# A change to a kernel

A Trainium2 kernel in raw Bass. Each change is traced through the code before it is run; then its result is given, and at the end why.

## The inputs

From the reference program:

~~~python
D_MODEL = 1024
BATCH = 1
SEQ = 512
DEPTH = 1
EPS = 1e-6
NEG_INF = -1e30
DN_HEADS = 4
DN_DK = 128
DN_DV = 128
DN_KEY_W = DN_HEADS * DN_DK
DN_VAL_W = DN_HEADS * DN_DV
DN_CONV = 4
DN_CHUNK = 64
N_DIR = 2
DA_GROUPS = ((128, 1), (512, 4), (2048, 16))
DA_HEADS = 4
DA_HD = 128
DA_W = len(DA_GROUPS) * DA_HEADS * DA_HD
RP_BUCKETS = 32
RP_MAX_DIST = 1024
PEER_HEADS = 8
PEER_NKEYS = 128
PEER_QDIM = 256
PEER_TOPK = 16
PEER_EXPERTS = PEER_NKEYS * PEER_NKEYS
PEER_TOKEN_BLOCK = 128
IN_WIDTHS = (DN_KEY_W, DN_KEY_W, DN_VAL_W, DN_VAL_W, N_DIR * DN_HEADS, N_DIR * DN_HEADS,
             DA_W, DA_W, DA_W, D_MODEL, D_MODEL)
DEPTH_2 = 2
GRID_W = 64
CTX_LEN = 256
HEAD_DIM = 64
GLA_HEADS = 4
NA_HEADS = 6
SWA_HEADS = 6
SWA_KV_HEADS = 2
GLA_W = GLA_HEADS * HEAD_DIM
NA_W = NA_HEADS * HEAD_DIM
SWA_W = SWA_HEADS * HEAD_DIM
SWA_KV_W = SWA_KV_HEADS * HEAD_DIM
MIX_WIDTH = GLA_W + NA_W + SWA_W
GLA_RANK = 16
GLA_TAU = 16.0
GLA_CHUNK = 64
NA_KH = 8
NA_KW = 16
def setup_inputs(seed=0):
    out = dict(first_inputs(seed))
    for name, value in second_inputs(seed + 1).items():
        if name != "x":
            out[name + "_2"] = value
    return out
def setup_inputs(seed=0):
    import zlib
    import numpy as np
    out = dict(_drawn_inputs(seed))
    spreads = {}
    factors = {'dn_out_norm': 3.353,
     'rel_bias': 2.728,
     'norm_final': 2.684,
     'norm_mix_2': 3.917,
     'norm_ffn_2': 2.669,
     'gla_wa2_f_2': 2.932,
     'gla_wa2_b_2': 2.67,
     'gla_norm_2': 7.765,
     'na_rpb_2': 8.0,
     'swa_sink_2': 8.0}
    for name, (base, spread) in spreads.items():
        noise = np.random.default_rng([zlib.crc32(name.encode()), seed]).standard_normal(out[name].shape)
        drawn = base * np.exp(spread * noise) if base else spread * noise
        out[name] = jnp.asarray(drawn.astype(out[name].dtype))
    for name, factor in factors.items():
        out[name] = (out[name] * factor).astype(out[name].dtype)
    return out
~~~

## The kernel

This version passes the check below. Parts that the changes do not touch are left out, as marked.

~~~python
import numpy as np
import concourse.bass as bass
from concourse import mybir
F32 = mybir.dt.float32
F32R = mybir.dt.float32r
U8 = mybir.dt.uint8
U32 = mybir.dt.uint32
I32 = mybir.dt.int32
ALU = mybir.AluOpType
ACT = mybir.ActivationFunctionType
AX = mybir.AxisListType
T = 512
# ... lines 13 to 51 left out
    def wait_ge(self, flag, *key):
        if self.tally.counting:
            return
        n = self.tally.value[flag, key]
        if self.passed.get(flag, 0) < n:
            self.x.wait_ge(self.tally.sem(flag), n)
            self.passed[flag] = n
# ... lines 59 to 77 left out
    def matmul(self, out, w, rhs, **k):
        n = width(rhs)
        self.spent += max(n / 2400 + 0.013, 0.058) if rhs.dtype == F32R else max(n * 0.00174, 0.11)
        return self
# ... lines 82 to 114 left out
class Weave:
    def __init__(self, do, seats):
        self.do, self.seats, self.order, self.placed = do, seats, [], set()
# ... lines 118 to 183 left out
    def pump(self):
        self.later, due = [x for x in self.later if x[0] > self.now()], [x for x in self.later if x[0] <= self.now()]
        for _, piece in due:
# ... lines 187 to 190 left out
    def flush(self):
        later, self.later = self.later, []
        for _, piece in later:
# ... lines 194 to 210 left out
    def __init__(self, kind, key, slab, n, groups, ring, lo="vector"):
        self.kind, self.key, self.slab, self.n, self.groups, self.ring, self.lo = kind, key, slab, n, groups, ring, lo
# ... lines 213 to 227 left out
def mixed(main, other):
    out, n = [], 0
    for i, u in enumerate(main):
# ... lines 231 to 234 left out
def coupled(main, halves):
    out, n, blocks = [], 0, len(halves) // 2
    for i, u in enumerate(main):
        upto = -(-blocks * (i + 1) // len(main))
        out += halves[2 * n:2 * upto] + [u]
        n = upto
    return out
def program(nc, io):
# ... lines 243 to 246 left out
    psum = nc.alloc_psum_tensor("ps", [128, 8, 512], F32)
    bank = [psum[:, i, :] for i in range(8)]
# ... lines 249 to 275 left out
    freed, turn, at = {}, {}, {}
# ... lines 277 to 324 left out
    def unit_tensor(t, i):
# ... lines 326 to 331 left out
        parts = [[gi] for gi in range(len(u.groups))] if u.each else [range(len(u.groups))]
        for part in parts:
            for gi in part:
# ... lines 335 to 339 left out
                for k, p in enumerate(grp.pairs):
# ... lines 341 to 349 left out
            for gi in part:
                grp = u.groups[gi]
                o = held(("out", u.kind, grp.out))[:, 0:u.n]
                for k, p in enumerate(grp.pairs):
# ... lines 354 to 361 left out
        two = [i0, i0 + 1]
# ... lines 363 to 399 left out
    def square_scalar(a, nm, use, c, x_sig, before=None, gain=1.0):
# ... lines 401 to 410 left out
    def sum_gpsimd(g, nm, use, c, before=None):
# ... lines 412 to 426 left out
    def root_scalar(a, nm, use, before=None, eps=EPS):
# ... lines 428 to 434 left out
    class Apply:
        def __init__(self, name, nm, use, pairs, gain, shift=None, late=(), once=False, before=None, eps=EPS, tap=None,
# ... lines 437 to 439 left out
            self.pairs = [Pair(p.hi, p.lo, ("apply_a", name, "hi", c), self.lower_sig(c), p.plain) for c, p in enumerate(pairs)]
        def lower_sig(self, c):
            return ("apply_g" if self.once and c < 3 else "apply_v", self.name, "lo", c)
        def scalar(self, a):
# ... lines 444 to 447 left out
            for c, p in enumerate(self.pairs):
# ... lines 449 to 472 left out
        def vector(self, v):
# ... lines 474 to 476 left out
            for c, p in enumerate(self.pairs):
# ... lines 478 to 569 left out
    msb = [sb(f"msb{i}", kb, [512]) for i, kb in enumerate((DA + 34, DA + 36, WK + 94, 134, 158, 199))]
    mod_at = {(0, 0): 6, (0, 1): 7, (0, 2): 6, (1, 0): 7, (1, 1): 6, (1, 2): 7}
    mod_seen = {}
    def mod_tensor(t, i):
        l, r, k, half = spine[i].key
        if k == 0 and half == 0:
# ... lines 576 to 578 left out
        for j in (2 * half, 2 * half + 1):
# ... lines 580 to 801 left out
    slot = [[sb(f"ch{d}_{i}", WK + 40 + 16 * d + 2 * i, [T]) for i in range(8)] for d in range(2)]
    half = [slice(0, 64), slice(64, 128)]
    def chain(d):
        B0, B1, B2, B3, B4, B5, B6, S = slot[d]
# ... lines 806 to 808 left out
        r1, r2 = half[d], half[1 - d]
# ... lines 810 to 818 left out
        def tensor(t):
            for step, n in enumerate(numbers):
# ... lines 821 to 848 left out
                for i in range(1, len(LEVELS)):
# ... lines 850 to 852 left out
                    for h in range(4):
                        for r in half:
# ... lines 855 to 860 left out
                    for h in range(4):
                        for r in half:
# ... lines 863 to 865 left out
                    for h in range(4):
                        for r in half:
# ... lines 868 to 921 left out
        def scalar(a):
            for step, n in enumerate(numbers):
# ... lines 924 to 964 left out
        def vector(v):
            for step, n in enumerate(numbers):
# ... lines 967 to 994 left out
                for r in half:
                    v.x.copy_predicated(X[r], over(lvl[r, d, 0]), heads(B1[:])[r, :, r]).then_inc(
                        *v.gives(cw, *(("x", step, 0) if r is half[1] else ("x0", step))))
                v.wait_ge(ca, "nlt", step)
                for r in half:
                    v.x.copy_predicated(Y[r], over(lvl[r, 1 - d, 0]), heads(B2[:])[r, :, r]).then_inc(
                        *v.gives(cw, *(("y", step, 0) if r is half[1] else ("y0", step))))
# ... lines 1002 to 1016 left out
                for r in half:
                    v.x.tensor_copy(heads(B5[:])[r, :, r], Y[r]).then_inc(*v.gives(cw, "diagonal", step, 0 if r is half[0] else 1))
# ... lines 1019 to 1028 left out
                begun = v.state.setdefault("chunks begun", set())
# ... lines 1030 to 1047 left out
        def gpsimd(g):
            for step, n in enumerate(numbers):
# ... lines 1050 to 1272 left out
    of = [sb(f"of{i}", WK + 66 - 4 * i, [T]) for i in range(2)]
# ... lines 1274 to 1350 left out
    def merge_vector(v, i, phase):
        o = spine[i].key
        c1, c2 = gate_buffer("dn", o), gate_buffer("da", o)
        if phase == 0:
# ... lines 1355 to 1357 left out
            v.x.tensor_tensor(c1[:], held(("out", "merge", (o, 0))), c1[:], ALU.mult).then_inc(*v.gives("merge_v", "dn", o))
            v.x.tensor_tensor(c2[:], held(("out", "merge", (o, 1))), c2[:], ALU.mult).then_inc(*v.gives("merge_v", "da", o))
            v.wait_ge("merge_v", "da", o)
            v.x.tensor_tensor(c1[:], c1[:], c2[:], ALU.add).then_inc(*v.gives("merge_v", "sum", o))
        else:
            v.wait_ge("merge_a", o)
            v.x.tensor_tensor(mg_lo[:, o], c1[:], mg_hi[:, o].bitcast(F32), ALU.subtract).then_inc(*v.gives("merge_v", "lo", o))
# ... lines 1365 to 1381 left out
    sums = {}
# ... lines 1383 to 1448 left out
    class Mixer:
# ... lines 1450 to 1496 left out
        def buf(self, key, shape, dt=F32, off=0.0, name=None):
            if key not in self.lay:
                return None
            return sb(f"{self.name}_{name or key}", self.base + self.lay[key] + off, shape, dt)
# ... lines 1501 to 1548 left out
    def gla(m):
        name, NT, NCH, n, full = m.name, m.NT, m.NCH, m.n, m.full
        groups = [(c0, p) for c0 in range(0, NCH, 4) for p in range(2)]
# ... lines 1552 to 1562 left out
        def tensor(t):
# ... lines 1564 to 1572 left out
            for d in range(2):
# ... lines 1574 to 1594 left out
                for c0, p in groups:
                    b = take(t, m.ring, (name, "cs", d, c0, p), ("gla_v", name, "cs", d, c0, p))
                    t.wait_ge("gla_a", name, "kt", d, 1)
                    t.wait_ge("gla_v", name, "gv", 1)
                    for x in range(2):
                        k = (c0 + 2 * x + p) // 2
# ... lines 1601 to 1604 left out
                    ins.then_inc(*t.gives("gla_t", name, "cs", d, c0, p))
                    yield 0.9 if (c0, p) != groups[-1] else 2.0
# ... lines 1607 to 1613 left out
                for k, c in enumerate(chunks(d)):
# ... lines 1615 to 1656 left out
        def scalar(a):
            for i in range(2):
                yield
            for d in range(2):
# ... lines 1661 to 1694 left out
                for _ in groups:
# ... lines 1696 to 1720 left out
        def vector(v):
# ... lines 1722 to 1726 left out
            for d in range(2):
# ... lines 1728 to 1759 left out
                for c0, p in groups:
                    v.wait_ge("gla_t", name, "cs", d, c0, p)
                    v.x.tensor_tensor(m.Sen[:, c0 + p:c0 + p + 3:2],
                                      held((name, "cs", d, c0, p)).rearrange("p (x i f) -> p x i f", x=2, i=2),
                                      m.bmask.unsqueeze(1).unsqueeze(1).broadcast_to([128, 2, 2, 128]), ALU.mult).then_inc(
                        *v.gives("gla_v", name, "cs", d, c0, p))
                    if (c0, p) != groups[-1]:
# ... lines 1767 to 1769 left out
                for k, c in enumerate(chunks(d)):
# ... lines 1771 to 1806 left out
        def gpsimd(g):
            for i in range(2):
                yield
            for d in range(2):
# ... lines 1811 to 1821 left out
                for _ in groups:
# ... lines 1823 to 1843 left out
                b = take(t, "ctx", (name, "turn", i), ("store_v", name, i))
                t.wait_ge(*(m.there("nv", i) if i < 3 else m.there("sv")))
                src = m.nvT[:, i] if i < 3 else m.svT[:]
                for n in range(2):
                    ins = t.x.transpose(b[:, 128 * n:128 * n + 128], src[:, 128 * n:128 * n + 128], ident)
                ins.then_inc(*t.gives("store_t", name, i))
                if i < 3:
                    yield 0.5
        def vector(v):
            for i in range(4):
                v.wait_ge("store_t", name, i)
                v.x.tensor_copy(m.r_nv[:, :, 128 * i:128 * i + 128] if i < 3 else m.r_sv,
                                held((name, "turn", i))[:, 0:256].rearrange("p (n f) -> p n f", n=2)).then_inc(
                    *v.gives("store_v", name, i))
                if i < 3:
                    yield
        def sync(y):
            for i in range(3):
                yield
            y.wait_ge("store_v", name, 3)
            for i in range(3):
                y.wait_ge(*m.there("nk", i))
            y.wait_ge(*m.there("sk"))
            y.wait_ge("gla_g", name, "final", 1)
            y.x.dma_start(res_dram[m.l], m.res[:]).then_inc(*y.landing("res_out", m.l))
        return {"tensor": tensor, "vector": vector, "sync": sync}
    class Item:
        def __init__(self, m, out, tile, n, cuts, vals, bias=None, sink=None):
            self.m, self.out, self.tile, self.n, self.cuts, self.vals, self.bias, self.sink = m, out, tile, n, cuts, vals, bias, sink
            self.key = (m.name, out, tile)
            self.count = -(-n // 256)
            self.half = [slice(n * p, n * p + n) for p in range(2)]
    class Lane:
        def __init__(self, m, items, S, x, groups, table=None, free=()):
            self.name, self.m, self.items, self.S, self.groups, self.table, self.free = f"{m.name}{items}{x}", m, items, S, groups, table, free
            st = sb(f"{m.name}_st{x}", (8.5 if m.lat else 8.75) + (x + 1) / 32, [8])
            self.least, self.sums, self.root, self.es = [st[:, 2 * j:2 * j + 2] for j in range(4)]
            self.x = x
    lists, assigned, group_of, busy, free_at, attended = {}, {}, {}, set(), {}, {}
    col = [slice(p, p + 1) for p in range(2)]
    def laying(t):
        return t is plan.seats["tensor"]
    def next_item(e, lane):
        k = e.state[lane.name] = e.state.get(lane.name, -1) + 1
        if laying(e):
            left = lists[lane.m.name, lane.items]
            for j in (k, k + 1):
                if (lane.name, j) not in assigned:
                    assigned[lane.name, j] = left.pop(0) if left else None
        return assigned[lane.name, k]
    def pick(t, lane, step, it):
        def left():
            return [g[:it.count] for g in lane.groups if not busy & set(g[:it.count])]
        if laying(t):
            while not left():
                yield Until(left)
            group_of[step, it.key] = min(left(), key=lambda g: max(free_at.get(b, 0.0) for b in g))
    def banks_of(step, it):
        g = group_of[step, it.key]
        return psum[:, g[0]:g[0] + len(g), :].rearrange("p a b -> p (a b)")
    def note(t, step, it, taken, after=0.0):
        if laying(t):
            for b in group_of[step, it.key]:
                (busy.add if taken else busy.discard)(b)
                free_at[b] = plan.now() + after
    def turned(it, k):
        return ("attend_a" if k % 2 == 0 else "attend_v", it.key, "turned", k)
    def cells(it, k):
        return slice(512 * k, min(512 * k + 512, 2 * it.n))
    def attend(lane):
        S, m = lane.S, lane.m
        def tensor(t):
            while it := next_item(t, lane):
                n = it.n
                yield When(("operands", m.name, it.out))
                if out_event(it):
                    yield When(out_event(it))
                yield from pick(t, lane, "scores", it)
                for b in group_of["scores", it.key]:
                    hold(t, b, ("attend_v", it.key, "least", 1) if it.bias is not None else ("attend_a", it.key, "exp", 1))
# ... lines 1924 to 1938 stand in the diff
                yield 4.0
                yield from pick(t, lane, "turn", it)
                note(t, "turn", it, True)
                sp = banks_of("turn", it)
                for b in group_of["turn", it.key]:
                    hold(t, b, ("attend_v", it.key, "out"))
                for k in range(it.count):
                    t.wait_ge("attend_v", it.key, "weights")
                    if cells(it, k).stop > n:
                        t.wait_ge("attend_a", it.key, "weights")
                    for b in range(4 * k, cells(it, k).stop // 128):
                        ins = t.x.transpose(sp[:, 128 * b:128 * b + 128], S[:, 128 * b:128 * b + 128], ident)
                    ins.then_inc(*t.gives("attend_t", it.key, "turn", k))
                yield 1.0
                values_tensor(t, it)
                for k in range(it.count):
                    t.wait_ge(*turned(it, k))
                for j in range(n // 128):
                    for p in range(2):
                        ins = t.x.matmul(sp[hs[p], 0:128], it.vals[p][j], S[:, n * p + 128 * j:n * p + 128 * j + 128],
                                         start=j == 0, stop=j == n // 128 - 1)
                ins.then_inc(*t.gives("attend_t", it.key, "out"))
                note(t, "turn", it, False, 0.6)
                if laying(t):
                    attended[it.m.name, it.out] = attended.get((it.m.name, it.out), 0) + 1
                    if attended[it.m.name, it.out] == m.NT:
                        yield Mark(("attended", m.name, it.out))
                yield 0.2
        def scalar(a):
            while it := next_item(a, lane):
                if it.count == 1:
                    yield
                sp = banks_of("scores", it)
                for f in lane.free:
                    a.wait_ge(*f)
                for p in range(2):
                    a.wait_ge("attend_v", it.key, "least", p)
                    a.x.activation(S[:, it.half[p]], (sp if it.bias is None else S)[:, it.half[p]], ACT.Exp,
                                   bias=lane.least[:, col[p]], scale=-1.0, accum_out=lane.sums[:, col[p]]).then_inc(
                        *a.gives("attend_a", it.key, "exp", p))
                if it.sink is not None:
                    a.wait_ge("attend_v", it.key, "below")
                    a.x.activation(lane.es, lane.es, ACT.Exp, bias=0.0, scale=1.0).then_inc(*a.gives("attend_a", it.key, "sink"))
                a.wait_ge("attend_v", it.key, "root", 1)
                a.x.activation(S[:, it.half[1]], S[:, it.half[1]], ACT.Copy, bias=0.0, scale=lane.root[:, col[1]]).then_inc(
                    *a.gives("attend_a", it.key, "weights"))
                yield
                sp = banks_of("turn", it)
                for k in range(0, it.count, 2):
                    a.wait_ge("attend_t", it.key, "turn", k)
                    a.x.activation(S[:, cells(it, k)], sp[:, cells(it, k)], ACT.Copy, bias=0.0, scale=1.0).then_inc(
                        *a.gives(*turned(it, k)))
                yield
                yield
        def vector(v):
            while it := next_item(v, lane):
                if it.count == 1:
                    yield
                sp = banks_of("scores", it)
                for f in lane.free:
                    v.wait_ge(*f)
                v.wait_ge("masks_v", "nsink")
                if it.bias is not None:
                    if lane.table is not None:
                        v.wait_ge(f"table{lane.x}", it.key)
                        v.wait_ge("table_g", lane.name)
                    else:
                        v.wait_ge("swm", m.l)
                    for p in range(2):
                        v.wait_ge("attend_t", it.key, "half" if p == 0 and it.n == 512 else "scores")
                        v.x.tensor_tensor_reduce(S[:, it.half[p]], sp[:, it.half[p]],
                                                 it.bias[p] if lane.table is None else lane.table[:, 256 * p:256 * p + 512], -1.0,
                                                 3e38 if it.sink is None else it.sink[:, col[p]], ALU.add, ALU.min,
                                                 lane.least[:, col[p]]).then_inc(*v.gives("attend_v", it.key, "least", p))
                else:
                    v.wait_ge("attend_t", it.key, "scores")
                    v.x.tensor_reduce(lane.least, sp[:, 0:2 * it.n].rearrange("p (h k) -> p h k", h=2), AX.X, ALU.min).then_inc(
                        *v.gives("attend_v", it.key, "own"))
                    v.wait_ge("attend_v", it.key, "own")
                    if it.sink is not None:
# ... lines 2019 to 2029 left out
                for p in range(2):
                    v.wait_ge("attend_a", it.key, "exp", p)
                    v.x.reciprocal(lane.root[:, col[p]], lane.sums[:, col[p]]).then_inc(*v.gives("attend_v", it.key, "root", p))
                    if p == 0:
                        v.wait_ge("attend_v", it.key, "root", 0)
                        v.x.tensor_scalar(S[:, it.half[0]], S[:, it.half[0]], lane.root[:, col[0]], None, ALU.mult).then_inc(
                            *v.gives("attend_v", it.key, "weights"))
                yield
                sp = banks_of("turn", it)
                for k in range(1, it.count, 2):
                    v.wait_ge("attend_t", it.key, "turn", k)
                    v.x.tensor_copy(S[:, cells(it, k)], sp[:, cells(it, k)]).then_inc(*v.gives(*turned(it, k)))
                yield
                v.wait_ge("attend_t", it.key, "out")
                out_idle(v, it)
                v.x.tensor_copy(out_of[m.name, it.out][:, 128 * it.tile:128 * it.tile + 128], sp[:, 0:128]).then_inc(
# ... lines 2046 to 2131 left out
    def ctx_items(m):
        out_o = [sb(f"{m.name}_o{x}", m.base + m.lay["nvT"] + x, [m.n]) for x in range(3)]
        items = []
        for i in range(6):
            out_of[m.name, i] = out_o[i % 3][:]
            for n in range(m.NT):
                tile, cuts, vals = slice(128 * n, 128 * n + 128), [], []
                for p in range(2):
                    h = 2 * i + p
                    q, k = (m.nq[hs[p], i, tile], m.r_nk[hs[p], i]) if i < 3 else (m.sq[hs[p], i - 3, tile], m.r_sk[hs[p], :])
                    cuts.append([(256 * p, 256 * p + 256, [(q, k)])])
                    vals.append([m.r_nv[:, x, 64 * h:64 * h + 64] if i < 3 else m.r_sv[:, x, 64 * p:64 * p + 64] for x in range(2)])
                items.append(Item(m, i, n, 256, cuts, vals, None, None if i < 3 else nsink[:, 6 * m.l + i - 3:6 * m.l + i + 1:3]))
# ... lines 2145 to 2147 left out
    def lat_buffers(m):
        def at_(name, kb, shape, dt=F32R):
            return sb(f"{m.name}_{name}", m.base + kb, shape, dt)
        m.nvtok, m.svtok = at_("nvtok", 0, [4, 2, 3, 128], F32), at_("svtok", 84, [4, 128], F32)
        m.slots = [[at_(f"{a}{x}", kb, shape) for a, kb, shape in zip(("nqd", "nql", "nks", "rks"), kbs, ([2, T], [T], [2, T], [2, 256]))]
                   for x, kbs in enumerate(((26, 20, 30, 54), (34, 42, 38, 44)))]
        outs = [sb(f"{m.name}_o{x}", m.base + kb, [T])[:] for x, kb in enumerate((96, 68, 70, 72))]
        for i in range(6):
            out_of[m.name, i] = outs[i % 4]
        m.sqs = [at_(f"sqs{i}", kb, [2, T]) for i, kb in enumerate((56, 62, 74))]
        m.skd, m.skl, m.rskl, m.swm = [sb(f"{m.name}_{a}", kb, shape, dt) for a, kb, shape, dt in
# ... lines 2159 to 2162 left out
    def near_items(m):
        items = []
        for i in range(3):
            nqd, nql, nks, rks = m.slots[i % 2]
            for n in range(m.NT):
                c0, tile, cuts, vals = min(max(16 * n - 8, 0), 32), slice(128 * n, 128 * n + 128), [], []
                for p in range(2):
                    h, o = 2 * i + p, 512 * p
                    kw = nks[:, p].rearrange("p (x w) -> p x w", x=2)[:, :, 4 * c0:4 * c0 + 128]
# ... lines 2172 to 2176 left out
                    cuts.append([(o + 256 * x, o + 256 * x + 256, both[x][0]) for x in range(2)])
                    vals.append(both[0][1] + both[1][1])
                items.append(Item(m, i, n, 512, cuts, vals, io["na_bias"][m.l, 2 * i:2 * i + 2, n].rearrange("h p w -> p h w")))
        return items
    def window_items(m):
        items = []
        for i in range(3):
            for n in range(m.NT):
                lo, hi = max(n - 1, 0), min(n + 2, 4)
                w, tile, cuts, vals, bias = 128 * (hi - lo), slice(128 * n, 128 * n + 128), [], [], []
                for p in range(2):
# ... lines 2188 to 2190 left out
                    pieces = [(a, b, m.skd[:, p, 128 * lo + a - near:128 * lo + b - near],
                               m.skl[hs[p], 128 * lo + a - near:128 * lo + b - near]) for a, b in zip(edges, edges[1:]) if b > a]
                    pieces.append((far, far + 256, m.rskd[:, p], m.rskl[hs[p]]))
                    pieces.sort(reverse=True, key=lambda x: x[0] if p else x[0] // 512)
                    q = m.sqs[i][:, p, tile]
                    cuts.append([(a, b, [(q, k2), (q[hs[p]], k1)]) for a, b, k2, k1 in pieces])
# ... lines 2197 to 2200 left out
                items.append(Item(m, 3 + i, n, w + 256, cuts, vals, bias, nsink[:, 6 * m.l + i:6 * m.l + i + 4:3]))
# ... lines 2202 to 2204 left out
    def values(m, i):
        def tensor(t):
            yield When((m.name, "mixed" if i else "qk done"))
            yield When(("evac", place_of["proj", (m, "nv", i)], 0))
            for y in range(2):
# ... lines 2210 to 2214 left out
                for k in range(4):
                    c0 = min(max(16 * (2 * y + k // 2) - 8, 0), 32)
                    a = 256 * (k % 2) + 4 * c0
# ... lines 2218 to 2232 left out
    def operands(m, i):
        nqd, nql, nks, rks = m.slots[i % 2]
        q, k, far = m.nq[:, i], m.nk[:, i], m.r_nk[:, i]
        def idle(e):
# ... lines 2237 to 2240 left out
            if i == 2:
                for n in range(m.NT):
                    e.wait_ge("attend_t", (m.name, 0, n), "scores")
# ... lines 2244 to 2363 left out
        S, B, free, groups = (
            (sb(f"{m.name}_NS0", m.base + 12, [1024]), sb(f"{m.name}_NB0", m.base + 46, [768]), [mixed_sig(m)], [(6, 7)]),
            (sb(f"{m.name}_NS1", m.base + 16, [1024]), sb(f"{m.name}_NB1", m.base + 22, [768]), [("gla_v", m.name, "gated", 1)],
             [(6, 7), (2, 3)]),
            (sb(f"{m.name}_NS2", 61, [1024]), sb(f"{m.name}_NB2", 75, [768]), [last_of("proj", (m, "sv", 0))],
             [(6, 7), (2, 3), (0, 1), (4, 5)]))[x]
# ... lines 2370 to 2393 left out
    def out_vector(v_, i, phase, gi):
# ... lines 2395 to 2400 left out
        else:
            v_.wait_ge(x_flag(v), "half", l, o)
        x = stream_of(v)[o]
        v_.x.scalar_tensor_tensor(x, held(("out", "mout", (v, l, part, o)))[:, 0:n], modv(l, v, 16 + o), x, ALU.mult, ALU.add).then_inc(
            *v_.gives(x_flag(v), "out" if part else "half", l, o))
    evac["mout"] = {"vector": out_vector}
    def out_units(l, v, n, pairs, ring):
        units = []
        for part in range(2):
            for s in range(4):
# ... lines 2411 to 2413 left out
                u.frees = lambda out: [(x_flag(out[0]), "out" if out[2] else "half", out[1], out[3])]
                units.append(u)
        return units
    def mixer_pairs(m):
        return [Pair(p.hi, p.lo, *((("gla_a", m.name, "hi", c), ("gla_v", m.name, "lo", c)) if c < 2 else
                                   (("split_a", m.name, c - 2), ("split_v", m.name, c - 2)))) for c, p in enumerate(m.pairs)]
    class Network:
        def __init__(self, l, v, n, pairs, places, ring, lo, free):
# ... lines 2422 to 2426 left out
            for half in range(2):
                for k in range(HALF * half, HALF * half + HALF):
                    for kind, w in (("fgate", "w_gate2"), ("fup", "w_up2")):
                        u = Unit(kind, (self, k), io[w][l * 22 + k], n, [Group(pairs, (self, k))], ring, lo[half])
# ... lines 2431 to 2433 left out
                for s in range(HALF):
                    groups = []
                    for b in range(8 * s, 8 * s + 8):
                        o, k = divmod(b, HALF)
                        if not groups or groups[-1].out[2] != o:
                            groups.append(Group([], (self, half, o), k == 0, False))
                        groups[-1].pairs.append(Pair(*self.hid[k], ("ffn_a", nm, "hi", HALF * half + k), ("ffn_v", nm, "lo", HALF * half + k)))
                        groups[-1].closes = k == HALF - 1
                    u = Unit("fdown", (self, half, s), io["w_down2"][(l * 2 + half) * HALF + s], n, groups, ring, lo[half])
# ... lines 2443 to 2473 left out
    def fdown_vector(v, i, phase):
        f, half, s = spine[i].key
        for gi, grp in enumerate(spine[i].groups):
            if grp.closes:
# ... lines 2478 to 2480 left out
                v.wait_ge(*(x_before(f.v, f.l, "down", o) if half == 0 else (x_flag(f.v), "halfdown", f.l, o)))
                v.x.scalar_tensor_tensor(x, held(("out", "fdown", grp.out))[:, 0:f.n], modv(f.l, f.v, 40 + o), x, ALU.mult,
                                         ALU.add).then_inc(*v.gives(x_flag(f.v), "down" if half else "halfdown", f.l, o))
    evac["fdown"] = {"vector": fdown_vector}
    pq = [sb(f"pq{i}", kb, [T]) for i, kb in enumerate((136, 138, 205))]
    keys = [sb(f"keys{i}", kb, [128]) for i, kb in enumerate((125, 125.5, 207))]
# ... lines 2487 to 2522 left out
    def route_tensor(t):
# ... lines 2524 to 2535 left out
        for n in range(4):
            for _ in range(12 if n < 3 else 11):
                yield 0.0
            if n < 3:
                b = take(t, "key", ("tile", n), ("route_v", "tile", n))
# ... lines 2541 to 2547 left out
    def route_gpsimd(g):
# ... lines 2549 to 2562 left out
        for n in range(4):
            for _ in range(13 if n < 3 else 12):
                yield
        yield from H1.gpsimd(g)
    def route_scalar(a):
# ... lines 2568 to 2571 left out
        for n in range(4):
            for _ in range(8):
# ... lines 2574 to 2610 left out
    def best_pairs(v, n):
# ... lines 2612 to 2653 left out
        v.x.scalar_tensor_tensor(af[:], su[:, 1], -2.0, su[:, 0], ALU.add, ALU.max).then_inc(*sig("row", n, 0))
        after("row", n, 0)
        v.x.scalar_tensor_tensor(af[:], su[:, 2], -8.0, af[:], ALU.add, ALU.max).then_inc(*sig("row", n, 1))
        after("row", n, 1)
        v.x.scalar_tensor_tensor(af[:], cf, -56.0, af[:], ALU.add, ALU.max).then_inc(*sig("row", n, 2))
        after("row", n, 2)
# ... lines 2660 to 2700 left out
        if n == 3:
            after("second", n)
            v.x.scalar_tensor_tensor(rows[:], i1f[:], 128.0, i2f[:], ALU.mult, ALU.add).then_inc(*sig("rows"))
            v.x.tensor_copy(rgate[:], gtf[:]).then_inc(*sig("row gates"))
# ... lines 2705 to 2714 left out
    ea = [sb(f"ea{i}", kb, [GT, 128]) for i, kb in enumerate((185, 187, 189, 136))]
    eb = [sb(f"eb{i}", kb, [GT, 128]) for i, kb in enumerate((191, 193, 195, 138))]
# ... lines 2717 to 2719 left out
    def dense_free(e):
        e.wait_ge("res_out", 0)
        for x in range(6):
            e.wait_ge("split_v", "c0", x)
# ... lines 2724 to 2785 left out
    gin = [sb(f"gin{i}", kb, [NG, GJ, 16]) for i, kb in enumerate((145, 157))]
    ag_hi = [sb(f"ag_hi{i}", kb, [GJ, TD], F32R) for i, kb in enumerate((97, 169))]
    ag_lo = [sb(f"ag_lo{i}", kb, [GJ, TD], F32R) for i, kb in enumerate((109, 181))]
# ... lines 2789 to 2856 left out
    fetched = [sb(f"fetched{i}", kb, [D]) for i, kb in enumerate((130, 134, 138, 121, 196))]
# ... lines 2858 to 2954 left out
    cm0 = Mixer("c0", 0, 1, TC, 145, True, c0mix.pairs)
# ... lines 2956 to 2961 left out
    cm1 = Mixer("c1", 1, 1, TC, 113, False, c1mix.pairs)
# ... lines 2963 to 2990 left out
    for i, u in enumerate(spine):
# ... lines 2992 to 3001 left out
    cm1.idle, cm1.idle_load = [("route_v", "row gates")], [("route_v", "row gates"), ("gla_t", "c0", "z", 1, 1)]
# ... lines 3003 to 3043 left out
              "add": {"scalar": add_scalar, "gpsimd": add_gpsimd}, "sum": {"tensor": lambda t, use: sum_tensor(t, sums[use]["nm"], use)}}
    def perform(e, piece):
# ... lines 3046 to 3055 left out
        elif kind == "all":
            if e.name in streams[what]:
                for _ in streams[what][e.name](e):
# ... lines 3059 to 3071 left out
        elif kind == "split":
            {"scalar": split_scalar, "vector": split_vector, "gpsimd": split_gpsimd}.get(e.name, lambda *_: None)(e, what)
# ... lines 3074 to 3083 left out
    spent, unsplit = set(), []
# ... lines 3085 to 3120 left out
    def mod_piece(i):
# ... lines 3122 to 3124 left out
        l, r, k, half = spine[i].key
        if k == KC - 1 and half == 1:
# ... lines 3127 to 3181 left out
    def lat(l, m, net, start_apply, ffn_apply):
# ... lines 3183 to 3195 left out
        def lane_start(lane, event):
            parts = attend(lane)
            def tensor(t):
                yield When(event)
                yield from parts["tensor"](t)
            plan.start(lane.name, {**parts, "tensor": tensor}, first=True)
# ... lines 3202 to 3256 left out
    def attend_ctx():
        for x in range(6):
            plan.post(("operands", "c0", x))
            plan.start(f"split c0 {x}", split_out(cm0, x), first=True)
        for lane in cm0_lanes:
            plan.start(lane.name, attend(lane), first=True)
    plan.start("gla c0", gla(cm0), then=lambda: plan.start("store c0", store(cm0), then=attend_ctx, first=True))
# ... lines 3264 to 3266 left out
    plan.post(("c0", "projected"))
    run(16 - NWQ)
    plan.drain("gla c0")
    plan.drain("store c0")
    plan.drain(*[lane.name for lane in cm0_lanes], *[f"split c0 {x}" for x in range(6)])
# ... lines 3272 to 3282 left out
    plan.start("gla c1", gla(cm1), then=lambda: plan.start("store c1", store(cm1), first=True), first=True)
    pair(True)
    run(len(cm1.units) - 2)
    plan.post(("c1", "projected"))
# ... lines 3287 to 3362 left out
def level_masks():
    i = np.arange(64)
    out = np.zeros((2, 64, 2, len(LEVELS), 64), np.float32)
    for n, b in enumerate(LEVELS):
        same = (i[:, None] // (2 * b)) == (i[None, :] // (2 * b))
# ... lines 3368 to 3384 left out
def dilated_bias(rel_bias):
    l = np.arange(128)
    out = np.zeros((4, 4, 128, 768), np.float32)
    for r in range(4):
# ... lines 3389 to 3391 left out
        for g, (k, col) in enumerate(((k0, 0), (k1, 512), (k1, 640))):
# ... lines 3393 to 3410 left out
    same = (p[:, None] // 64) == (p[None, :] // 64)
# ... lines 3412 to 3418 left out
    same = (p[:, None] // 64) == (p[None, :] // 64)
# ... lines 3420 to 3498 left out
~~~

## The check

Each version is built for the chip and then run in the instruction-level simulator with its race detector on. The run must end, and the outputs must be finite and agree with the reference within bounds. A version can fail by a data race, a semaphore race, a deadlock, NaN or inf, wrong values, a read of memory that it has not written, or a refusal by the build. The simulator fills memory that was never written with NaN and refuses most reads of bytes that still belong to an earlier tile.

## Change 1, to the kernel above

~~~diff
--- before.py
+++ after.py
@@ -1924,15 +1924,18 @@
                 note(t, "scores", it, it.count == 1, 3.5)
                 sp = banks_of("scores", it)
                 operands_tensor(t, it)
-                shared = {c0 // 512 for c0, _, _ in it.cuts[0]}
+                shared = {c0 // 512 for c0, _, _ in it.cuts[0]} & {c0 // 512 for c0, _, _ in it.cuts[1]}
                 for p in range(2):
                     if p and it.count == 1:
                         yield 0.5
-                    for c0, c1, parts in it.cuts[p]:
-                        if p and c0 // 512 in shared:
+                    pieces = sorted(it.cuts[p], key=lambda x: x[0] // 512 in shared) if p else it.cuts[p]
+                    whole, halves = [[(c0, c1, *parts[k]) for c0, c1, parts in pieces if k < len(parts)] for k in range(2)]
+                    row = halves + whole if p and not shared else whole + halves
+                    banks = [c0 // 512 for c0, _, _, _ in row]
+                    for k, (c0, c1, q, key) in enumerate(row):
+                        if p and banks[k] in shared:
                             t.wait_ge("attend_t", it.key, "half")
-                        for k, (q, key) in enumerate(parts):
-                            ins = t.x.matmul(sp[:, c0:c1], q, key, start=k == 0, stop=k == len(parts) - 1)
+                        ins = t.x.matmul(sp[:, c0:c1], q, key, start=banks[k] not in banks[:k], stop=banks[k] not in banks[k + 1:])
                     ins.then_inc(*t.gives("attend_t", it.key, "scores" if p else "half"))
                 note(t, "scores", it, False, 3.5)
                 yield Mark(("swept", it.key))
~~~

### Trace

1. The diff, hunk by hunk. `shared` becomes the banks in both `it.cuts[0]` and `it.cuts[1]`. `pieces` keeps the p=0 order and, for p=1, puts unshared banks first. `whole` and `halves` collect parts 0 and 1. `row` is `whole + halves`, or `halves + whole` for p=1 when nothing is shared. `banks` lists the bank of each matmul. The "half" wait is tested against `banks[k]`. `start` is true only on the first matmul of a bank in the row, and `stop` only on the last. Touched: the `sp` score banks and the flags "half" and "scores". There is no new buffer and no new semaphore.

2. Does the new `shared` lose a wait? The old test asked whether a p=1 piece's bank lies in the p=0 banks. Every p=1 bank is by definition in the cuts[1] set, so intersecting with it leaves the test unchanged. Context item, n=256: pieces 0:256 and 256:512, shared={0}. Window item, n=640: p=0 covers 0 to 639 (banks 0, 1), p=1 covers 640 to 1279 (banks 1, 2), shared={1}. For n=512 it is banks {0} and {1}, shared empty. The wait set is the same, and `passed` makes repeats free. Closed.

3. Are any parts lost by `range(2)`? Context: `[(q, k)]`, one part, so `halves` is empty and `row` has one entry. Window: `[(q, k2), (q[hs[p]], k1)]`, two parts. Near: `both[x][0]` is built in omitted lines. The slots hold `nqd`, `nql`, `nks`, `rks`, which fits a stacked product plus a low product, but the part count is not printed. The verdict does not rest on it.

4. Does a `start=False` first write to a piece add to stale data? Near, p=0, two pieces in bank 0: row = W(0:256), W(256:512), H(0:256), H(256:512). banks=[0,0,0,0]; start=[T,F,F,F]; stop=[F,F,F,T]. The Trainium skill's PSUM page states that a first-flag matmul clears the bits of the whole 2 KiB bank over the quadrants it writes, and that a later matmul overwrites where the bit is clear and adds where it is set. W(0:256) clears the bank and sets columns 0:256. W(256:512) finds clear bits and overwrites. Both H find set bits and add. The output has 128 rows (`tile` is 128 wide), so all four quadrants are cleared. The sum is complete.

5. Near, p=1: row = H(512:768), H(768:1024), W(512:768), W(768:1024), banks=[1,1,1,1]. The first H clears bank 1, the second overwrites, and both W add. A piece without a half would meet clear bits and be overwritten by its whole. Only the fp32 order of two terms changes.

6. Window, n=640. The print gives a far piece of 256 columns and edge-cut near pieces; `edges` is in omitted lines, but the old matmuls already required one bank per piece. For p=0 the sort puts bank 1 before bank 0. Each bank gets one start, on its first whole, and its other pieces behave as in step 4. For p=1 a layout with near 640:1024 and far 1024:1280 gives pieces [bank 2, bank 1], so row = W2, W1, H2, H1, banks=[2,1,2,1], start=[T,T,F,F], stop=[F,F,T,T]. W2 needs no wait; W1 waits for "half".

7. Does W1's clear in bank 1 damage p=0's columns 512:640? "half" hangs on the last p=0 matmul of the row, and matmuls complete in program order, so all p=0 terms have landed. Only bits are cleared, data stays, and no p=0 matmul follows. Context is the same: p=1 starts at 256:512 after "half" and columns 0:256 keep their values. Closed by the wait.

8. Do row tiles collide? A half uses K=64 at `hs[p]`: the visible window entry reads `q[hs[p]]`. The PSUM page warns that two TensorE writes from different row tiles into one bank collide. With n=512 the p=0 row ends in halves on tile `hs[0]` into bank 0, followed at once by p=1 halves on `hs[1]` into bank 1. These can overlap, and the banks differ. With n=640 and a shared bank 1, p=1 keeps `whole + halves`, begins with a 128-row whole in bank 2, and touches bank 1 only after "half". In context there are no halves, and the second matmul waits. Within one p all halves share a tile, and a whole spans the rows of that tile. Within one item, reordered halves therefore never share a bank across tiles without the "half" wait between them.

9. Do readers see partial scores or collide? For n=512 `vector` waits for "half" and reads `sp[:, 0:512]`, bank 0, while p=1 writes bank 1. "half" is on the last half matmul of p=0, after every whole. Other widths wait for "scores", which is on the last matmul of p=1; in-order completion covers the rest. `ins` is always bound, since `row` is never empty.

10. Could the semaphores deadlock? "half" is incremented once after the p=0 row, before any p=1 wait on the same queue, and counts are unchanged. The `yield 0.5` for count 1 stays between the groups, with the bank marked taken by `note`. Operands are the same tuples as before, ready after `operands_tensor`, so no new read precedes its writer.

11. Could the per-bank `stop` leave a piece open? The page says that flag has no effect on the chip, and each bank's last matmul carries it before "half" or "scores". The p=1 start in a shared bank comes after p=0's stop. A builder that counted groups by columns would object, but no printed line shows one.

12. Weighing: no fault found. The riskiest access is p=1 halves beside p=0 halves on different row tiles, closed by disjoint banks or, in a shared bank, by the "half" wait. Next is the single start per bank, closed by the clear covering the whole bank. The unseen near part count leaves a small doubt. The forecast is a pass.

Verdict before the run: it passes the check (chance of passing: 86 in 100).

### Result

The version passed the check. It also gave the right result on a Trainium2 chip.

## Why change 1 passed

A near version failed with a data race:

~~~text
PsumBankConflict: PSUM bank conflict (core 0): PE WRITE(ps) and the earlier PE WRITE(ps) both use PSUM bank 2, partitions 0-31, and nothing orders them: the earlier instruction is PE instruction #4629 and engine PE is only synchronized with PE instructions through #4628. PSUM collision: two Tensor Engine matmuls from different row tiles (stationary operands at SBUF partitions 0 and 64, tiling mode 64x128) write the same PSUM bank quadrant (partitions 0-127 and 0-127) without ordering. The PE array runs different row tiles of one tiling mode concurrently; on trn2 this is NRT error 1004 (PSUM_COLLISION) at 4 or more fp32 columns per matmul and silently wrong sums at 1-2 columns.
[cut]
~~~

From that version to this one:

~~~diff
--- before.py
+++ after.py
@@ -1925,12 +1925,16 @@
                 sp = banks_of("scores", it)
                 operands_tensor(t, it)
-                touched = set()
+                shared = {c0 // 512 for c0, _, _ in it.cuts[0]} & {c0 // 512 for c0, _, _ in it.cuts[1]}
                 for p in range(2):
                     if p and it.count == 1:
                         yield 0.5
-                    whole, halves = [[(c0, c1, *parts[k]) for c0, c1, parts in it.cuts[p] if len(parts) > k] for k in range(2)]
-                    for c0, c1, q, key in halves + whole if p else whole + halves:
-                        ins = t.x.matmul(sp[:, c0:c1], q, key, start=c0 // 512 not in touched, stop=True)
-                        touched.add(c0 // 512)
+                    pieces = sorted(it.cuts[p], key=lambda x: x[0] // 512 in shared) if p else it.cuts[p]
+                    whole, halves = [[(c0, c1, *parts[k]) for c0, c1, parts in pieces if k < len(parts)] for k in range(2)]
+                    row = halves + whole if p and not shared else whole + halves
+                    banks = [c0 // 512 for c0, _, _, _ in row]
+                    for k, (c0, c1, q, key) in enumerate(row):
+                        if p and banks[k] in shared:
+                            t.wait_ge("attend_t", it.key, "half")
+                        ins = t.x.matmul(sp[:, c0:c1], q, key, start=banks[k] not in banks[:k], stop=banks[k] not in banks[k + 1:])
                     ins.then_inc(*t.gives("attend_t", it.key, "scores" if p else "half"))
                 note(t, "scores", it, False, 3.5)
~~~

The easiest break is two TensorE row tiles writing one score bank with nothing between them. Context items pack p=0 at 0:256 and p=1 at 256:512 of one bank, with operands `m.nq[hs[p], i, tile]` on different row tiles. A window item with n=640 has p=0 in banks 0 and 1, p=1 in banks 1 and 2, and its second parts use `q[hs[p]]`.

`if p and banks[k] in shared:` followed by `t.wait_ge("attend_t", it.key, "half")` orders p=1 after the last p=0 matmul wherever a bank is shared. Without a shared bank, the adjacent halves go to different banks.

The near version had no such wait and always used `halves + whole` for p=1. Its message reports exactly this: stationary operands at partitions 0 and 64, bank 2, two PE writes unordered. It does not say whether a context or a window item supplied the pair. The rule is in the message and in the Trainium skill's PSUM page.

A single start per bank is also sound. By that page the flag clears the written quadrants of the whole bank, so later pieces overwrite first and then add. Where p=1 starts again in a shared bank, p=0's sums are complete and only bits are cleared.

The trace in hindsight. The forecast was right. Step 8 decided it, with step 2 showing that the new `shared` keeps every wait of the old test. Steps 4 to 7 covered the bank-wide clear. The recount agrees: n=640 gives columns 0 to 639 and 640 to 1279, sharing bank 1; n=512 shares none; context shares bank 0. Step 3 left the near part count open and step 6 assumed a cut layout, since `edges` is left out. The pass settles for this build that one start and one stop per bank are accepted, the doubt of step 11, and the chip run gave the right result.

To carry over. Where several pieces share one start flag, check that it comes first in the bank and that no unfinished sum is there.
